# A change to a kernel

A Trainium2 kernel in Tile. Each change is traced through the code before it is run; then its result is given, and at the end why.

## The inputs

From the reference program:

~~~python
D_MODEL = 1024
BATCH = 1
SEQ = 256
DEPTH = 2
HEAD_DIM = 64
MOBA_HEADS = 8
MOBA_BLOCK = 256
MOBA_TOPK = 3
SB_HEADS = 8
MLA_HEADS = 8
MLA_Q_LORA = 256
MLA_KV_LORA = 128
MLA_NOPE = 64
MLA_ROPE = 32
MLA_V = 64
MLA_QK = MLA_NOPE + MLA_ROPE
ROPE_THETA = 500000.0
PARTIAL_ROT = HEAD_DIM // 4
Q_BLOCK = 128
D_FF = 2816
N_BRANCH = 3
BRANCH_W = 512
N_SUB = 3
EPS = 1e-6
MOBA_W = MOBA_HEADS * HEAD_DIM
SB_W = SB_HEADS * HEAD_DIM
SPLIT_1 = 3 * MOBA_W
SPLIT_2 = SPLIT_1 + 3 * SB_W
SPLIT_3 = SPLIT_2 + MLA_Q_LORA
SPLIT_4 = SPLIT_3 + MLA_KV_LORA
SPLIT_5 = SPLIT_4 + MLA_ROPE
N_IN = SPLIT_5 + N_BRANCH * D_MODEL
kernel_name = 'hybrid_moba_stickbreak_mla_macaron'
_drawn_inputs = setup_inputs
def setup_inputs(seed: int = 0) -> dict:
    key = jax.random.key(seed)
    ks = jax.random.split(key, 20)
    f32 = jnp.float32
    nrm = lambda k, shape, fan: jax.random.normal(k, shape, f32) * fan ** -0.5
    return {
        'x': jax.random.normal(ks[0], (BATCH, SEQ, D_MODEL), f32),
        'c': jax.random.normal(ks[1], (BATCH, D_MODEL), f32),
        'ada_w': 0.2 * nrm(ks[2], (DEPTH, D_MODEL, N_SUB * 3 * D_MODEL), D_MODEL),
        'ada_b': 0.01 * jax.random.normal(ks[3], (DEPTH, N_SUB * 3 * D_MODEL), f32),
        'norm_pre': 1.0 + 0.05 * jax.random.normal(ks[4], (DEPTH, N_SUB, D_MODEL), f32),
        'norm_post': 1.0 + 0.05 * jax.random.normal(ks[5], (DEPTH, N_SUB, D_MODEL), f32),
        'ffn_w_gate': nrm(ks[6], (DEPTH, 2, D_MODEL, D_FF), D_MODEL),
        'ffn_w_up': nrm(ks[7], (DEPTH, 2, D_MODEL, D_FF), D_MODEL),
        'ffn_w_down': nrm(ks[8], (DEPTH, 2, D_FF, D_MODEL), D_FF),
        'mix_w_in': nrm(ks[9], (DEPTH, D_MODEL, N_IN), D_MODEL),
        'mix_b_gate': 0.1 * jax.random.normal(ks[10], (DEPTH, N_BRANCH, D_MODEL), f32),
        'mla_q_norm': 1.0 + 0.05 * jax.random.normal(ks[11], (DEPTH, MLA_Q_LORA), f32),
        'mla_w_uq': nrm(ks[12], (DEPTH, MLA_Q_LORA, MLA_HEADS * MLA_QK), MLA_Q_LORA),
        'mla_kv_norm': 1.0 + 0.05 * jax.random.normal(ks[13], (DEPTH, MLA_KV_LORA), f32),
        'mla_w_ukv': nrm(ks[14], (DEPTH, MLA_KV_LORA, MLA_HEADS * (MLA_NOPE + MLA_V)), MLA_KV_LORA),
        'mix_w_branch': nrm(ks[15], (DEPTH, N_BRANCH, BRANCH_W, D_MODEL), BRANCH_W),
        'mix_w_out': nrm(ks[16], (DEPTH, D_MODEL, D_MODEL), D_MODEL),
    }
def setup_inputs(seed=0):
    import zlib
    import numpy as np
    out = dict(_drawn_inputs(seed))
    spreads = {}
    factors = {'mla_q_norm': 4.768}
    for name, (base, spread) in spreads.items():
        noise = np.random.default_rng([zlib.crc32(name.encode()), seed]).standard_normal(out[name].shape)
        drawn = base * np.exp(spread * noise) if base else spread * noise
        out[name] = __import__('jax').numpy.asarray(drawn.astype(out[name].dtype))
    for name, factor in factors.items():
        out[name] = (out[name] * factor).astype(out[name].dtype)
    return out
~~~

## The kernel

This version passes the check below.

~~~python
import math
from contextlib import ExitStack
import numpy as np
import concourse.bass as bass
import concourse.tile as tile
from concourse import mybir
from concourse._compat import with_exitstack
from concourse.masks import make_identity
F32 = mybir.dt.float32
F32R = mybir.dt.float32r
BF = mybir.dt.bfloat16
AF = mybir.ActivationFunctionType
OP = mybir.AluOpType
AX = mybir.AxisListType
D = 1024
S = 256
DFF = 2816
KC = D // 128
EPS = 1e-6
NEG = -1e30
@with_exitstack
def trunk(ctx, tc, x, c, vecs, ada_w, w_gate, w_up, w_down, w_in, w_uq, w_ukv, w_branch, w_out, rope, out):
    nc = tc.nc
    depth = ada_w.shape[0]
    PSUM = bass.MemoryType.PSUM
    const = ctx.enter_context(tc.tile_pool(name="const", bufs=1))
    res = ctx.enter_context(tc.tile_pool(name="res", bufs=1))
    rawp = ctx.enter_context(tc.tile_pool(name="rawp", bufs=2))
    hip = ctx.enter_context(tc.tile_pool(name="hip", bufs=6))
    lop = ctx.enter_context(tc.tile_pool(name="lop", bufs=6))
    adap = ctx.enter_context(tc.tile_pool(name="adap", bufs=2))
    small = ctx.enter_context(tc.tile_pool(name="small", bufs=2))
    psum = ctx.enter_context(tc.tile_pool(name="psum", bufs=1, space=PSUM))
    def ps(cols=S, rows=128, kind="lin"):
        t = psum.tile([128, 512], F32, name=kind, bufs={"lin": 4, "att": 3, "sum": 1}[kind])
        return t[:rows, :cols]
    ident = const.tile([128, 128], F32, name="ident")
    make_identity(nc, ident)
    identb = const.tile([128, 128], BF, name="identb")
    nc.vector.tensor_copy(identb, ident)
    onesn = {}
    for n in (D, 256, 128):
        onesn[n] = const.tile([128, 1], F32, name=f"ones{n}")
        nc.vector.memset(onesn[n], 1.0 / n)
    epst = const.tile([128, 1], F32, name="epst")
    nc.vector.memset(epst, EPS)
    scr_stack = ExitStack()
    scr = scr_stack.enter_context(tc.tile_pool(name="scr", bufs=1))
    zf = scr.tile([128, 128], F32, name="zf")
    nc.gpsimd.memset(zf, 0.0)
    mf = scr.tile([128, 128], F32, name="mf")
    nc.gpsimd.affine_select(out=mf, in_=zf, compare_op=OP.is_ge, fill=NEG, base=0,
                            pattern=[[-1, 128]], channel_multiplier=1)
    mask_qk = const.tile([128, 128], BF, name="mask_qk")
    nc.vector.tensor_copy(mask_qk, mf)
    mf2 = scr.tile([128, 128], F32, name="mf2")
    nc.gpsimd.affine_select(out=mf2, in_=zf, compare_op=OP.is_gt, fill=NEG, base=0,
                            pattern=[[1, 128]], channel_multiplier=-1)
    mask_kq = const.tile([128, 128], BF, name="mask_kq")
    nc.vector.tensor_copy(mask_kq, mf2)
    negones = const.tile([128, 128], F32, name="negones")
    nc.gpsimd.memset(negones, -1.0)
    negtri = const.tile([128, 128], F32, name="negtri")
    nc.gpsimd.affine_select(out=negtri, in_=negones, compare_op=OP.is_ge, fill=0.0, base=0,
                            pattern=[[-1, 128]], channel_multiplier=1)
    def table_after(name, *behind):
        with ExitStack() as es:
            for ins in behind:
                es.enter_context(tc.issue_after(ins.ins))
            nc.scalar.preload_act_table_set(name)
    LOG_EXP = "natural_log_exp_and_others"
    SQRT = "sqrt_and_others"
    nvec = [depth * 24, depth * 72, depth * 24, depth * 24, depth * 2, depth]
    vt = const.tile([128, sum(nvec)], F32, name="vecs")
    gpre, adab, gpost, bgate, qng, kvng = [vt[:, sum(nvec[:i]):sum(nvec[:i + 1])] for i in range(len(nvec))]
    adab = adab.rearrange("p (l n) -> p l n", l=depth)
    ropet = const.tile([128, 4, S], F32, name="ropet")
    xTt = res.tile([128, KC, S], F32, name="xT")
    xT = [xTt[:, k, :] for k in range(KC)]
    cb = const.tile([128, D], F32, name="cb")
    crow = scr.tile([1, D], F32, name="crow")
    one = scr.tile([1, 128], F32, name="one")
    nc.vector.memset(one, 1.0)
    nc.sync.dma_start(crow, c)
    for k in range(0, KC, 2):
        nc.sync.dma_start(xTt[:, k:k + 2, :], x[:, k:k + 2, :])
    nc.sync.dma_start(vt, vecs)
    for i in range(0, D, 512):
        p = ps(512)
        nc.tensor.matmul(p, one, crow[:, i:i + 512], start=True, stop=True)
        silu = nc.scalar.activation(cb[:, i:i + 512], p, AF.Silu)
    table_after(SQRT, silu)
    scr_stack.close()
    modc = const.tile([128, depth, 9, KC], F32, name="modc")
    def ada_dot(raw, l, i, k):
        nc.vector.scalar_tensor_tensor(raw, raw, 1.0, cb, op0=OP.mult, op1=OP.mult, accum_out=modc[:, l, i, k:k + 1])
    ada_todo = [(l, i, k) for l in range(depth) for i in range(9) for k in range(KC)][2 * KC:]
    ada_pos = [0]
    anchor = []
    def ada_until(l, s, part):
        n = min(24 * (3 * l + s) + int(24 * part), len(ada_todo))
        while ada_pos[0] < n:
            al, i, k = ada_todo[ada_pos[0]]
            raw = adap.tile([128, D], F32, name="ada")
            nc.sync.dma_start(raw, ada_w[al, i * D + k * 128:i * D + k * 128 + 128, :])
            with tc.issue_after(anchor[-1].ins):
                ada_dot(raw, al, i, k)
            if k == KC - 1:
                nc.vector.tensor_add(modc[:, al, i, :], modc[:, al, i, :], adab[:, al, i * KC:i * KC + KC])
            ada_pos[0] += 1
    hold = []
    def wsplit(src, kc, ncols, into=None, raws=None):
        step = max(1, min(kc, 1024 // ncols))
        src = src.rearrange("(k p) n -> p k n", p=128)
        if raws is None:
            raw = rawp.tile([128, kc, ncols], F32, name="raw")
            nc.sync.dma_start(raw, src)
            raws = [raw[:, a:min(kc, a + step), :] for a in range(0, kc, step)]
        else:
            for i, raw in enumerate(raws):
                nc.sync.dma_start(raw, src[:, i * step:(i + 1) * step, :])
        parts = []
        for a in range(0, kc, step):
            b = min(kc, a + step)
            if into is None:
                hi = hip.tile([128, b - a, ncols], F32R, name="whi")
                lo = lop.tile([128, b - a, ncols], F32R, name="wlo")
            else:
                hi, lo = [t[:, a:b, :] for t in into]
            with ExitStack() as es:
                for ins in hold:
                    es.enter_context(tc.issue_after(ins.ins))
                nc.scalar.copy(hi, raws[a // step])
                nc.vector.tensor_sub(lo, raws[a // step], hi.bitcast(F32))
            parts.append((hi, lo))
        return lambda i, k, cols=slice(None): parts[k // step][i][:, k % step, cols]
    def mm3(o, whi, wlo, ahi, alo, start, stop):
        nc.tensor.matmul(o, whi, ahi, start=start, stop=False)
        nc.tensor.matmul(o, whi, alo, start=False, stop=False)
        nc.tensor.matmul(o, wlo, ahi, start=False, stop=stop)
    def lin(o, w, wk, cols, act, ak, nk, start, stop):
        for k in range(nk):
            mm3(o, w(0, wk + k, cols), w(1, wk + k, cols), act(0, ak + k), act(1, ak + k),
                start and k == 0, stop and k == nk - 1)
    def mean_of(sqs, n, ahead=False, kind="sum"):
        t = ps(512, kind=kind)
        st = t[:, 0:2]
        for i, sq in enumerate(sqs):
            with tc.high_priority(offset=2000 if ahead and i == len(sqs) - 1 else 0):
                for h in range(2):
                    nc.tensor.matmul(st[:, h:h + 1], sq[:, h * 128:(h + 1) * 128], onesn[n],
                                     start=(i == 0 and h == 0), stop=(i == len(sqs) - 1), skip_group_check=True)
        return t
    def rstd_from(t, ahead=False):
        st = t[:, 0:2]
        with tc.high_priority(offset=2000 if ahead else 0):
            rs = small.tile([128, 2], F32, name="rs")
            ins = nc.scalar.activation(rs, st, AF.Sqrt, bias=epst)
            nc.vector.reciprocal(rs, rs)
            bc = t[:, 256:512]
            for h in range(2):
                nc.tensor.matmul(bc[:, h * 128:(h + 1) * 128], rs[:, h:h + 1].to_broadcast([128, 128]), ident,
                                 start=True, stop=True, skip_group_check=True)
        return bc, ins
    def rstd_of(sqs, n, ahead=False):
        return rstd_from(mean_of(sqs, n, ahead), ahead)
    def sum_sq(acc, src, first):
        if first:
            nc.scalar.activation(acc, src, AF.Square)
        else:
            sq = small.tile([128, S], F32, name="sq")
            nc.scalar.activation(sq, src, AF.Square)
            anchor[:] = [nc.vector.tensor_add(acc, acc, sq)]
    hTt = [res.tile([128, KC, S + 2], F32R, name=f"h{i}") for i in range(2)]
    hT = [[t[:, k, :] for k in range(KC)] for t in hTt]
    hact = lambda i, k: hT[i][k][:, :S]
    yT = res.tile([128, KC, S], F32, name="yT")
    sqp = res.tile([128, S], F32, name="sqp")
    sqx = res.tile([128, S], F32, name="sqx")
    sqm = res.tile([128, S], F32, name="sqm")
    sql = res.tile([128, S], F32, name="sql")
    def scale_col(l, s, acol, ks=slice(0, KC)):
        nc.vector.scalar_tensor_tensor(acol[:, ks], modc[:, l, 3 * s + 1, ks],
                                       1.0, gpre[:, (3 * l + s) * 8:(3 * l + s) * 8 + 8][:, ks], op0=OP.add, op1=OP.mult)
    def modulated(l, s, k, acol, rp):
        hi, lo = [t[k] for t in hT]
        t = small.tile([128, S], F32, name="pn", bufs=4)
        nc.vector.scalar_tensor_tensor(t, xT[k], acol[:, k:k + 1], rp, op0=OP.mult, op1=OP.mult)
        b = modc[:, l, 3 * s, k:k + 1]
        nc.scalar.activation(hi[:, :S], t, AF.Identity, bias=b)
        anchor[:] = [nc.vector.scalar_tensor_tensor(lo[:, :S], t, b, hi[:, :S].bitcast(F32),
                                                    op0=OP.add, op1=OP.subtract)]
    def enter(l, s, res_w, first):
        acol = small.tile([128, KC], F32, name="acol")
        scale_col(l, s, acol)
        ax, ay = small.tile([128, S], F32, name="sq"), sqx
        with tc.high_priority(offset=2000):
            nc.vector.tensor_scalar(ax, xT[0], acol[:, 0:1], None, op0=OP.mult)
            nc.vector.tensor_scalar(ay, yT[:, 0, :], acol[:, 0:1], None, op0=OP.mult)
        rs, _ = rstd_of([sqp, sqm, sql], D, True)
        bb = modc[:, l, 3 * s, :][:, :, None].to_broadcast([128, KC, 2])
        hi, lo = [t[:, :, S:S + 2] for t in hTt]
        nc.vector.tensor_copy(hi, bb)
        nc.vector.tensor_sub(lo, bb, hi.bitcast(F32))
        done = []
        for k in range(KC):
            hi, lo = hT[0][k], hT[1][k]
            with tc.high_priority(offset=2000):
                if k == 0:
                    nc.vector.tensor_mul(ay, ay, rs)
                    head = nc.vector.tensor_add(hi[:, :S], ay, ax)
                with tc.issue_after(head.ins) if k < 2 else ExitStack():
                    nc.vector.tensor_mul(yT[:, k, :], yT[:, k, :], rs)
                nc.vector.tensor_add(xT[k], xT[k], yT[:, k, :])
                if k > 0:
                    hold[:] = [nc.scalar.activation(hi[:, :S], xT[k], AF.Copy, scale=acol[:, k:k + 1])]
                last = nc.vector.scalar_tensor_tensor(lo[:, :S], xT[k], acol[:, k:k + 1], hi[:, :S].bitcast(F32),
                                               op0=OP.mult, op1=OP.subtract)
                sum_sq(sqx, xT[k], k == 0)
            order = [(t, i, j) for i, j in ((0, 0), (1, 0), (0, 1)) for t in first]
            for (p, w, cols), i, j in (order if k < KC - 1 else sorted(order, key=lambda o: first.index(o[0]))):
                done.append(nc.tensor.matmul(p, w(i, k, cols), (hi, lo)[j], start=(k == 0 and i == j == 0),
                                             stop=(k == KC - 1 and j == 1)))
        hold.append(last)
        with tc.high_priority(offset=2000):
            with tc.issue_after(done[96].ins):
                t = mean_of([sqx], D, True)
            bc, _ = rstd_from(t, True)
            rp = small.tile([128, S], F32, name="rpre", bufs=1)
            nc.scalar.copy(rp, bc)
        def finish(ks=slice(0, KC)):
            with tc.high_priority(offset=2000):
                for k in range(KC)[ks]:
                    modulated(l, s, k, acol, bc)
        return rp, finish
    def shift_col(p, scale=1.0):
        b = small.tile([128, 1], F32, name="shift", bufs=8)
        nc.vector.tensor_scalar(b, p[:, S:S + 1], scale, None, op0=OP.mult)
        return b
    def post_col(l, s, res_w):
        g = small.tile([128, KC], F32, name="gcol")
        nc.vector.scalar_tensor_tensor(g, modc[:, l, 3 * s + 2, :], 1.0,
                                       gpost[:, (3 * l + s) * 8:(3 * l + s) * 8 + 8], op0=OP.add, op1=OP.mult)
        if res_w != 1.0:
            nc.vector.tensor_scalar(g, g, res_w, None, op0=OP.mult)
        return g
    def out_tile(n, p, g):
        if n < KC - 1:
            if n < KC - 2:
                sum_sq(sqp, p, n == 0)
            else:
                nc.scalar.activation(sqm, p, AF.Square)
            nc.scalar.activation(yT[:, n, :], p, AF.Copy, scale=g[:, n:n + 1])
        else:
            nc.scalar.activation(sql, p, AF.Square)
            nc.vector.tensor_scalar(yT[:, n, :], p, g[:, n:n + 1], None, op0=OP.mult)
    NF = DFF // 128
    def ffn(l, f, s, res_w, opening=None, ahead=None):
        with ExitStack() as es:
            midp = es.enter_context(tc.tile_pool(name="mid", bufs=1))
            ftmp = es.enter_context(tc.tile_pool(name="ftmp", bufs=2))
            if opening is None:
                wdp = es.enter_context(tc.tile_pool(name="wdp", bufs=1))
            mid = [[midp.tile([128, S], F32R, name=f"mid{i}_{n}") for n in range(NF)] for i in range(2)]
            sg = {}
            last_silu = [None]
            def evac(src, n, p, r=None):
                if src == 0:
                    sg[n] = ftmp.tile([128, S], F32, name="sg", bufs=4) if r is None else yT[:, n, :]
                    if r is None:
                        last_silu[0] = nc.scalar.activation(sg[n], p[:, :S], AF.Silu)
                    else:
                        with tc.high_priority(offset=2000 if n < 3 else 0):
                            nc.vector.tensor_mul(sg[n], p[:, :S], r)
                            b = shift_col(p)
                        nc.scalar.activation(sg[n], sg[n], AF.Silu, bias=b)
                else:
                    m = ftmp.tile([128, S], F32, name="m")
                    if r is None:
                        nc.vector.tensor_mul(m, p[:, :S], sg[n])
                    else:
                        nc.vector.tensor_mul(m, p[:, :S], r)
                        nc.vector.scalar_tensor_tensor(m, m, shift_col(p), sg[n], op0=OP.add, op1=OP.mult)
                    nc.scalar.copy(mid[0][n], m)
                    anchor[:] = [nc.vector.tensor_sub(mid[1][n], m, mid[0][n].bitcast(F32))]
            W = (w_gate[l, f], w_up[l, f])
            ws = {(0, 0): ahead} if ahead else {}
            def weights(src, n):
                g, j = divmod(n - n0, 2)
                if (src, g) not in ws:
                    c0 = (n0 + 2 * g) * 128
                    ws[src, g] = wsplit(W[src][:, c0:min(c0 + 256, DFF)], KC, min(256, DFF - c0))
                return ws[src, g], slice(j * 128, j * 128 + 128)
            n0 = NO if opening else 0
            todo = [(src, n) for g in range(n0, NF, 2) for src in (0, 1) for n in range(g, min(g + 2, NF))]
            if opening is None:
                todo = ([(0, n) for n in range(6)] + [(1, n) for n in range(6)] + todo[12:])
                first = [(ps(S + 2, kind="lin" if i < 4 else "att"),) + weights(*t) for i, t in enumerate(todo[:6])]
                rp, finish = enter(l, s, res_w, first)
                evac(*todo[0], first[0][0], rp)
                finish()
                for i in range(1, 6):
                    evac(*todo[i], first[i][0], rp)
                todo = todo[6:]
            else:
                opening(W, evac)
            for i, (src, n) in enumerate(todo):
                ada_until(l, s, 0.9 * i / len(todo))
                p = ps()
                w, cols = weights(src, n)
                lin(p, w, 0, cols, hact, 0, KC, True, True)
                evac(src, n, p)
            table_after(SQRT, last_silu[0])
            mact = lambda i, k: mid[i][k]
            gc = post_col(l, s, 0.5)
            if opening is not None:
                wdp = es.enter_context(tc.tile_pool(name="wdp", bufs=1))
            for g in range(D // 256):
                pp = [ps(), ps()]
                for k0 in range(0, NF, 8):
                    kc = min(8, NF - k0)
                    w = wsplit(w_down[l, f][k0 * 128:(k0 + kc) * 128, g * 256:(g + 1) * 256], kc, 256,
                               [wdp.tile([128, kc, 256], F32R, name=f"wd{k0}_{i}") for i in range(2)] if g == 3 and k0 else None)
                    for j in range(2):
                        lin(pp[j], w, 0, slice(j * 128, (j + 1) * 128), mact, k0, kc, k0 == 0, k0 + kc == NF)
                for j in range(2):
                    out_tile(2 * g + j, pp[j], gc)
                ada_until(l, s, 1)
    def mixer(l, s, res_w):
        with ExitStack() as es:
            mp = es.enter_context(tc.tile_pool(name="mix", bufs=1))
            at = es.enter_context(tc.tile_pool(name="att", bufs=2))
            R = slice(64, 96)
            swap16 = [(i ^ 16) for i in range(32)]
            swap8 = [(i ^ 8) if i < 16 else i for i in range(32)]
            def win(c0, ncols):
                return wsplit(w_in[l][:, c0:c0 + ncols], KC, ncols)
            def rope_parts(xa, sh, shape, part, tab, mask):
                nc.vector.stream_shuffle(sh, xa, mask)
                C = ropet[part, tab, :]
                Sn = ropet[part, tab + 1, :]
                if len(shape) == 3:
                    C = C[:, None, :].to_broadcast(shape)
                    Sn = Sn[:, None, :].to_broadcast(shape)
                nc.vector.tensor_mul(sh, sh, Sn)
                nc.vector.tensor_mul(xa, xa, C)
            def rope_apply(xa, sh, shape, part, tab, mask):
                rope_parts(xa, sh, shape, part, tab, mask)
                nc.vector.tensor_add(xa, xa, sh)
            def sub_norm(src, nk, gcol, name):
                sq = small.tile([128, S], F32, name="sqs")
                for k in range(nk):
                    sum_sq(sq, src[:, k, :], k == 0)
                t = mean_of([sq], nk * 128, kind="att")
                yield
                rs, ins = rstd_from(t)
                hi = mp.tile([128, nk, S], F32R, name=name + "hi")
                lo = mp.tile([128, nk, S], F32R, name=name + "lo")
                for k in range(nk):
                    nc.vector.scalar_tensor_tensor(src[:, k, :], src[:, k, :], gcol[:, k:k + 1], rs,
                                                   op0=OP.mult, op1=OP.mult)
                    nc.scalar.copy(hi[:, k, :], src[:, k, :])
                    nc.vector.tensor_sub(lo[:, k, :], src[:, k, :], hi[:, k, :].bitcast(F32))
                yield (lambda i, k: (hi, lo)[i][:, k, :]), ins
            cols = [slice(0, 128), slice(128, 256)]
            def chunk_pieces(dst, c0, scale, done=0):
                ws = {}
                def piece(n):
                    if n // 2 not in ws:
                        ws[n // 2] = win(c0 + (n // 2) * 256, 256)
                    p = ps()
                    lin(p, ws[n // 2], 0, cols[n % 2], hact, 0, KC, True, True)
                    nc.scalar.activation(dst[:, n, :], p, AF.Copy, scale=scale)
                return [(2.6, lambda n=n: piece(n)) for n in range(done, 4)]
            def token_pieces(dst, c0):
                ws = {}
                def piece(g, t):
                    if g not in ws:
                        ws[g] = win(c0 + g * 256, 256)
                    w = ws[g]
                    p = ps()
                    ts = cols[t]
                    for k in range(KC):
                        mm3(p, hT[0][k][:, ts], hT[1][k][:, ts], w(0, k), w(1, k), k == 0, k == KC - 1)
                    nc.scalar.copy(dst[:, t, g * 256:(g + 1) * 256], p)
                return [(2.6, lambda g=g, t=t: piece(g, t)) for g in range(2) for t in range(2)]
            def gate_pieces(n, name, box):
                ws = {}
                def piece(m):
                    if m == 0:
                        box["g"] = mp.tile([128, 8, S], F32, name=name)
                    if m // 2 not in ws:
                        ws[m // 2] = win(3488 + n * D + (m // 2) * 256, 256)
                    p = ps()
                    lin(p, ws[m // 2], 0, cols[m % 2], hact, 0, KC, True, True)
                    b = 24 * l + 8 * n + m
                    nc.scalar.activation(box["g"][:, m, :], p, AF.Identity, bias=bgate[:, b:b + 1])
                    if m == KC - 1:
                        box["sig"] = nc.scalar.activation(box["g"], box["g"], AF.Sigmoid)
                        if n != 2:
                            table_after(LOG_EXP, box["sig"])
                return [(2.6, lambda m=m: piece(m)) for m in range(KC)]
            def branch_pieces(n, y, box, done=None):
                ws = {}
                def piece(m):
                    if m // 4 not in ws:
                        ws[m // 4] = wsplit(w_branch[l, n][:, (m // 4) * 512:(m // 4) * 512 + 512], 4, 512)
                    p = ps()
                    lin(p, ws[m // 4], 0, slice((m % 4) * 128, (m % 4) * 128 + 128), y["act"], 0, 4, True, True)
                    nc.vector.tensor_mul(box["g"][:, m, :], p, box["g"][:, m, :])
                    if done is not None:
                        done(m)
                return [(1.3, lambda m=m: piece(m)) for m in range(KC)]
            def weighted(y, po, wT, v, h):
                hd = slice(h * 64, h * 64 + 64)
                nc.tensor.matmul(y[po:po + 64, :], v[:, 0, hd], wT[:, 0:S], start=True, stop=False,
                                 skip_group_check=True)
                nc.tensor.matmul(y[po:po + 64, 128:S], v[:, 1, hd], wT[:, S:S + 128], start=False, stop=True,
                                 skip_group_check=True)
            def softmax_head(q, k):
                sc = ps(384, kind="att")
                nc.tensor.matmul(sc[:, 0:128], q[:, 0:128], k[:, 0:128], start=True, stop=False)
                nc.tensor.matmul(sc[:, 0:128], identb, mask_qk, start=False, stop=True)
                nc.tensor.matmul(sc[:, 128:384], q[:, 128:256], k[:, 0:256], start=True, stop=False,
                                 skip_group_check=True)
                nc.tensor.matmul(sc[:, 256:384], identb, mask_qk, start=False, stop=True, skip_group_check=True)
                nm = at.tile([128, 2], F32, name="nm", bufs=3)
                sm = at.tile([128, 2], F32, name="sm", bufs=3)
                P = at.tile([128, 384], F32, name="P", bufs=3)
                for t, cs in ((0, slice(0, 128)), (1, slice(128, 384))):
                    nc.vector.reduce_max(nm[:, t:t + 1], sc[:, cs], axis=AX.X, negate=True)
                    last_exp[0] = nc.scalar.activation(P[:, cs], sc[:, cs], AF.Exp, bias=nm[:, t:t + 1],
                                                       accum_out=sm[:, t:t + 1])
                r = at.tile([128, 2], F32, name="r", bufs=3)
                nc.vector.reciprocal(r, sm)
                for t, cs in ((0, slice(0, 128)), (1, slice(128, 384))):
                    anchor[:] = [nc.vector.tensor_scalar(P[:, cs], P[:, cs], r[:, t:t + 1], None, op0=OP.mult)]
                yield
                pt = ps(384, kind="att")
                for i in range(3):
                    nc.tensor.transpose(pt[:, i * 128:(i + 1) * 128], P[:, i * 128:(i + 1) * 128], ident)
                wT = at.tile([128, 384], F32, name="wT")
                nc.scalar.copy(wT, pt)
                yield wT
            def stick_head(q, k):
                z = ps(384, kind="att")
                nc.tensor.matmul(z[:, 0:256], k[:, 0:128], q[:, 0:256], start=True, stop=False,
                                 skip_group_check=True)
                nc.tensor.matmul(z[:, 256:384], k[:, 128:256], q[:, 128:256], start=False, stop=False,
                                 skip_group_check=True)
                nc.tensor.matmul(z[:, 0:128], identb, mask_kq, start=False, stop=False, skip_group_check=True)
                nc.tensor.matmul(z[:, 256:384], identb, mask_kq, start=False, stop=False, skip_group_check=True)
                e = at.tile([128, 384], F32, name="P", bufs=3)
                nc.scalar.activation(e, z, AF.Abs)
                nc.scalar.activation(e, e, AF.Exp, scale=-1.0)
                nc.scalar.activation(e, e, AF.Ln, bias=1.0)
                anchor[:] = [nc.vector.scalar_tensor_tensor(e, z, 0.0, e, op0=OP.max, op1=OP.add)]
                yield
                nc.tensor.matmul(z[:, 0:256], negtri, e[:, 0:256], start=False, stop=False, skip_group_check=True)
                nc.tensor.matmul(z[:, 128:256], negones, e[:, 256:384], start=False, stop=False,
                                 skip_group_check=True)
                nc.tensor.matmul(z[:, 256:384], negtri, e[:, 256:384], start=False, stop=True,
                                 skip_group_check=True)
                wT = at.tile([128, 384], F32, name="wT")
                nc.scalar.activation(wT, z, AF.Exp)
                yield wT
            last_exp = [None]
            def attend(fn, q, k, v, box, fill, lag):
                hi = mp.tile([128, 4, S], F32R, name="ybhi", bufs=2)
                lo = mp.tile([128, 4, S], F32R, name="yblo", bufs=2)
                box["act"] = lambda i, k: (hi, lo)[i][:, k, :]
                gens, wts, ys = {}, {}, {}
                NS = 9 + lag
                done, spent, total = 0, 0.0, sum(w for w, _ in fill)
                for t in range(NS):
                    h = t - lag - 1
                    if h >= 0:
                        if h % 2 == 0:
                            ys[h // 2] = ps(S, kind="sum")
                        y = ys[h // 2]
                        weighted(y, 64 * (h % 2), wts.pop(h), v, h)
                        if h % 2:
                            nc.scalar.copy(hi[:, h // 2, :], y)
                            nc.vector.tensor_sub(lo[:, h // 2, :], y, hi[:, h // 2, :].bitcast(F32))
                    if 0 <= t - lag < 8:
                        wts[t - lag] = next(gens.pop(t - lag))
                    if t < 8:
                        gens[t] = fn(q(t), k(t))
                        next(gens[t])
                    while done < len(fill) and (spent < total * (t + 1) / NS or t == NS - 1):
                        spent += fill[done][0]
                        fill[done][1]()
                        done += 1
                        progress()
            steps = [0]
            def progress():
                steps[0] += 1
                if steps[0] % 2 == 0:
                    ada_until(l, s, min(1.0, max(0, steps[0] - 14) / 54))
            wb = [win(1536 + 256 * i, 256) for i in range(3)]
            first = [(ps(S + 2, kind="lin" if i < 4 else "att"), wb[i // 2], cols[i % 2]) for i in range(6)]
            rp, finish = enter(l, s, res_w, first)
            qkb = mp.tile([128, 8, S], F32, name="km")
            vb = mp.tile([128, 2, 512], F32, name="vm")
            qka = mp.tile([128, 8, S], F32, name="qk")
            va = mp.tile([128, 2, 512], F32, name="v")
            def evac_first(i):
                p, dst, scale = first[i][0], qkb[:, i, :], 0.125 if i < 4 else 1.0
                with tc.high_priority(offset=2000 if i < 2 else 0):
                    nc.vector.tensor_mul(dst, p[:, :S], rp)
                    nc.scalar.activation(dst, dst, AF.Identity, bias=shift_col(p, scale), scale=scale)
            evac_first(0)
            finish(slice(0, 4))
            evac_first(1)
            finish(slice(4, 8))
            for i in range(2, 6):
                evac_first(i)
            for _, piece in chunk_pieces(qkb[:, 4:8], 2048, 1.0, 2):
                piece()
            cq, ckv, kr = yT[:, 0:2, :], yT[:, 2:3, :], yT[:, 3, :]
            wq, wk = win(3072, 256), win(3328, 160)
            for w, cs, dst in ((wq, cols[0], cq[:, 0, :]), (wq, cols[1], cq[:, 1, :]), (wk, cols[0], ckv[:, 0, :]),
                               (wk, slice(64, 160), kr[:96])):
                p = ps(S, dst.shape[0])
                lin(p, w, 0, cs, hact, 0, KC, True, True)
                nc.scalar.copy(dst, p)
            norms = []
            for i, (_, piece) in enumerate(token_pieces(vb, 2560)):
                piece()
                if i == 1:
                    norms = [sub_norm(cq, 2, qng[:, 2 * l:2 * l + 2], "cqn"),
                             sub_norm(ckv, 1, kvng[:, l:l + 1], "ckn")]
                    for n in norms:
                        next(n)
            (cqn, i0), (ckn, i1) = [next(n) for n in norms]
            table_after(LOG_EXP, i0, i1)
            krs = mp.tile([128, 4, S], F32, name="sh")[R, 0, :]
            rope_apply(kr[R], krs, [32, S], R, 2, swap16)
            krot = mp.tile([128, S], F32, name="krot")
            nc.vector.tensor_copy(krot[R], kr[R])
            def rope_half(qk, a):
                sh = mp.tile([128, 4, S], F32, name="sh")
                rope_apply(qk[:, 4 * a:4 * a + 4, :], sh, [128, 4, S], slice(0, 128), 0, swap8)
            qm, km, vm = yT, qkb, vb
            def up_pieces():
                ws = {}
                def w_of(name):
                    if name not in ws:
                        ws[name] = wsplit(w_uq[l], 2, 768) if name == "q" else wsplit(w_ukv[l], 1, 1024)
                    return ws[name]
                def q_up(h):
                    p = ps()
                    lin(p, w_of("q"), 0, slice(64 * h, 64 * h + 128), cqn, 0, 2, True, True)
                    for j in range(2):
                        nc.scalar.activation(qm[:64, h + j, :], p[64 * j:64 * j + 64], AF.Copy, scale=96 ** -0.5)
                def q_rot(a):
                    p = ps()
                    lin(p, w_of("q"), 0, slice(512 + 128 * a, 640 + 128 * a), cqn, 0, 2, True, True)
                    nc.scalar.activation(rot[:, a, :], p, AF.Copy, scale=96 ** -0.5)
                    if a == 1:
                        sh = mp.tile([128, 4, S], F32, name="sh")[:, 0:2, :]
                        rope_parts(rot, sh, [128, 2, S], slice(0, 128), 2, swap16)
                        for j in range(4):
                            part = slice(32 * j, 32 * j + 32)
                            nc.vector.tensor_add(qm[R].rearrange("p (a j) s -> p a j s", j=4)[:, :, j, :],
                                                 rot[part], sh[part])
                def k_up(h):
                    if h == 0:
                        nc.vector.tensor_copy(km[R], krot[R][:, None, :].to_broadcast([32, 8, S]))
                    p = ps()
                    lin(p, w_of("k"), 0, slice(64 * h, 64 * h + 128), ckn, 0, 1, True, True)
                    for j in range(2):
                        nc.scalar.copy(km[:64, h + j, :], p[64 * j:64 * j + 64])
                def v_up(t):
                    w = w_of("k")
                    vv = [w(i, 0, slice(512, 1024)) for i in range(2)]
                    p = ps(512)
                    mm3(p, ckn(0, 0)[:, cols[t]], ckn(1, 0)[:, cols[t]], vv[0], vv[1], True, True)
                    nc.scalar.copy(vm[:, t, :], p)
                rot = mp.tile([128, 2, S], F32, name="rot")
                return ([(0.65, lambda a=a: q_rot(a)) for a in range(2)]
                        + [(0.65, lambda h=h: q_up(h)) for h in range(0, 8, 2)]
                        + [(0.33, lambda h=h: k_up(h)) for h in range(0, 8, 2)]
                        + [(0.65, lambda t=t: v_up(t)) for t in range(2)])
            def of64(qk, c0):
                return lambda h: qk[64 * (h % 2):64 * (h % 2) + 64, c0 + h // 2, :]
            ga, gb, gc = {}, {}, {}
            yc, ya, yb = {}, {}, {}
            qa_p = chunk_pieces(qka[:, 0:4], 0, 0.125)
            ka_p = chunk_pieces(qka[:, 4:8], 512, 1.0)
            ropes = [(0, lambda a=a: rope_half(qka, a)) for a in range(2)]
            attend(stick_head, of64(qkb, 0), of64(qkb, 4), vb, yb,
                   qa_p + ka_p + ropes[:1] + token_pieces(va, 1024) + ropes[1:], 1)
            def add_a(m):
                nc.vector.tensor_add(gb["g"][:, m, :], gb["g"][:, m, :], ga["g"][:, m, :])
            attend(softmax_head, of64(qka, 0), of64(qka, 4), va, ya,
                   up_pieces() + gate_pieces(1, "ga", gb) + branch_pieces(1, yb, gb), 2)
            attend(softmax_head, lambda h: qm[:96, h, :], lambda h: km[:96, h, :], vm, yc,
                   gate_pieces(0, "gb", ga) + branch_pieces(0, ya, ga, add_a) + gate_pieces(2, "gb", gc), 2)
            table_after(SQRT, last_exp[0], gc["sig"])
            def add_c(m):
                g = gc["g"][:, m, :]
                nc.vector.tensor_add(g, g, gb["g"][:, m, :])
                nc.scalar.copy(hT[0][m][:, :S], g)
                nc.vector.tensor_sub(hT[1][m][:, :S], g, hT[0][m][:, :S].bitcast(F32))
            for _, piece in branch_pieces(2, yc, gc, add_c):
                piece()
            ada_until(l, s, 1)
            gcol = post_col(l, s, 1.0)
            for g in range(4):
                if g == 2:
                    ahead = wsplit(w_gate[l, 1][:, :256], KC, 256, raws=[mp.tile([128, 4, 256], F32, name=n) for n in ("v", "vm")])
                w = wsplit(w_out[l][:, g * 256:(g + 1) * 256], KC, 256,
                           [mp.tile([128, KC, 256], F32R, name=n) for n in (("ga", "gb"), ("km", "qk"))[g - 2]]
                           if g > 1 else None)
                pp = [ps(), ps()]
                for k0, nk in ((0, KC - 1), (KC - 1, 1)) if g == 0 else ((0, KC),):
                    for j in range(2):
                        lin(pp[j], w, k0, cols[j], hact, k0, nk, k0 == 0, k0 + nk == KC)
                for j in range(2):
                    out_tile(2 * g + j, pp[j], gcol)
                ada_until(l, s, 1)
        return ahead
    NO = 6
    def open_ada(k, pool):
        raw = pool.tile([128, 2, D], F32, name="oada", bufs=3)
        nc.sync.dma_start(raw, ada_w[0].rearrange("(i k p) n -> p k i n", p=128, k=KC)[:, k, 0:2, :])
        for i in range(2):
            ada_dot(raw[:, i, :], 0, i, k)
        nc.vector.tensor_add(modc[:, 0, 0:2, k], modc[:, 0, 0:2, k],
                             adab[:, 0].rearrange("p (i k) -> p i k", k=KC)[:, 0:2, k])
    def opening(W, evac):
        with tc.tile_pool(name="open", bufs=2) as op:
            with tc.high_priority(offset=2000):
                for k in range(0, KC, 2):
                    sq = yT[:, k:k + 2, :]
                    if k < 4:
                        nc.vector.tensor_mul(sq, xTt[:, k:k + 2, :], xTt[:, k:k + 2, :])
                    else:
                        nc.scalar.activation(sq, xTt[:, k:k + 2, :], AF.Square)
                    if k > 0:
                        nc.vector.tensor_add(yT[:, 0:2, :], yT[:, 0:2, :], sq)
                nc.vector.tensor_add(yT[:, 0, :], yT[:, 0, :], yT[:, 1, :])
                bc, _ = rstd_of([yT[:, 0, :]], D)
                rp = small.tile([128, S], F32, name="rpre", bufs=1)
                nc.scalar.copy(rp, bc)
            acol = small.tile([128, KC], F32, name="acol")
            banks = [ps(512, kind="lin" if j < 4 else "att") for j in range(NO)]
            def load(k):
                raw = rawp.tile([128, 2, NO * 128], F32, name="raw")
                for a in range(2):
                    nc.sync.dma_start(raw[:, a, :], W[a][k * 128:(k + 1) * 128, :NO * 128])
                parts = []
                for a in range(2):
                    hi = hip.tile([128, NO * 128], F32R, name="whi")
                    lo = lop.tile([128, NO * 128], F32R, name="wlo")
                    nc.scalar.copy(hi, raw[:, a, :])
                    nc.vector.tensor_sub(lo, raw[:, a, :], hi.bitcast(F32))
                    parts.append((hi, lo))
                return parts
            open_ada(0, op)
            parts = load(0)
            for k in range(KC):
                if k + 1 < KC:
                    ahead = load(k + 1)
                    open_ada(k + 1, op)
                with tc.high_priority(offset=2000 if k == 0 else 0):
                    scale_col(0, 0, acol, slice(k, k + 1))
                    modulated(0, 0, k, acol, rp)
                for j in range(NO):
                    for a in range(2):
                        o = banks[j][:, a * 256:(a + 1) * 256]
                        whi, wlo = [t[:, j * 128:(j + 1) * 128] for t in parts[a]]
                        last = k == KC - 1 and a == 1
                        for i, (wt, act) in enumerate(((whi, 0), (whi, 1), (wlo, 0))):
                            nc.tensor.matmul(o, wt, hact(act, k), start=(k == 0 and a == 0 and i == 0),
                                             stop=(last and i == 2), skip_group_check=True)
                parts = ahead
        nc.sync.dma_start(ropet, rope.rearrange("r p s -> p r s"))
        for j in range(NO):
            evac(0, j, banks[j][:, :256])
            evac(1, j, banks[j][:, 256:])
    for l in range(depth):
        ffn(l, 0, 0, 0.5, opening if l == 0 else None)
        ahead = mixer(l, 1, 0.5)
        ffn(l, 1, 2, 1.0, ahead=ahead)
    rs, _ = rstd_of([sqp, sqm, sql], D)
    for k in range(0, KC, 2):
        for j in range(k, k + 2):
            nc.vector.tensor_mul(yT[:, j, :], yT[:, j, :], rs)
            nc.vector.tensor_add(xT[j], xT[j], yT[:, j, :])
        nc.sync.dma_start(out[:, k:k + 2, :], xTt[:, k:k + 2, :])
def _rope_tables():
    def table(n_rot):
        inv = np.power(np.float32(500000.0), -np.arange(0, n_rot, 2, dtype=np.float32) / np.float32(n_rot))
        ang = np.arange(S, dtype=np.float32)[:, None] * inv[None, :].astype(np.float32)
        return np.cos(ang).T.astype(np.float32), np.sin(ang).T.astype(np.float32)
    r = np.zeros((4, 128, S), np.float32)
    r[0] = 1.0
    c, s = table(16)
    for h in (0, 64):
        r[0, h:h + 8] = c
        r[0, h + 8:h + 16] = c
        r[1, h:h + 8] = -s
        r[1, h + 8:h + 16] = s
    c, s = table(32)
    for h in range(0, 128, 32):
        r[2, h:h + 16] = c
        r[2, h + 16:h + 32] = c
        r[3, h:h + 16] = -s
        r[3, h + 16:h + 32] = s
    return r
def _layout(inp):
    def columns(a):
        return np.asarray(a).reshape(-1, 128)
    depth = inp['ada_w'].shape[0]
    x = np.asarray(inp['x']).reshape(S, KC, 128).transpose(2, 1, 0)
    vecs = np.concatenate([columns(inp[n]) for n in ('norm_pre', 'ada_b', 'norm_post', 'mix_b_gate',
                                                     'mla_q_norm', 'mla_kv_norm')]).T
    uq = np.asarray(inp['mla_w_uq']).reshape(depth, 256, 8, 96)
    ukv = np.asarray(inp['mla_w_ukv']).reshape(depth, 128, 8, 128)
    def parts(w):
        return np.concatenate([w[..., :64].reshape(depth, w.shape[1], -1), w[..., 64:].reshape(depth, w.shape[1], -1)],
                              axis=2)
    arrays = {'x': x, 'c': inp['c'], 'vecs': vecs, 'ada_w': np.asarray(inp['ada_w']).transpose(0, 2, 1)}
    for n in ('ffn_w_gate', 'ffn_w_up', 'ffn_w_down', 'mix_w_in'):
        arrays[n] = inp[n]
    arrays['mla_w_uq'], arrays['mla_w_ukv'] = parts(uq), parts(ukv)
    for n in ('mix_w_branch', 'mix_w_out'):
        arrays[n] = inp[n]
    arrays['rope'] = _rope_tables()
    return {n: np.ascontiguousarray(a) for n, a in arrays.items()}
def kernel(**inputs):
    import concourse.bacc as _bacc
    from concourse.bass_utils import run_bass_kernel_spmd as _run
    nc = _bacc.Bacc("TRN2", target_bir_lowering=False, num_devices=1)
    arrays, args = {}, []
    for name, a in _layout(inputs).items():
        arrays[f"in_{name}_dram"] = a
        args.append(nc.dram_tensor(f"in_{name}_dram", a.shape, mybir.dt.from_np(a.dtype), kind="ExternalInput").ap())
    args.append(nc.dram_tensor("out_0_dram", (128, KC, S), F32, kind="ExternalOutput").ap())
    with tile.TileContext(nc) as tc:
        trunk(tc, *args)
    r = _run(nc, [arrays], core_ids=[0])
    return np.ascontiguousarray(r.results[0]["out_0_dram"].transpose(2, 1, 0)).reshape(1, S, D)
~~~

## The check

Each version is built for the chip and then run in the instruction-level simulator with its race detector on. The run must end, and the outputs must be finite and agree with the reference within bounds. A version can fail by a data race, a semaphore race, a deadlock, NaN or inf, wrong values, a read of memory that it has not written, or a refusal by the build. The simulator fills memory that was never written with NaN and refuses most reads of bytes that still belong to an earlier tile. Tile gives a tile its slot at its first write; tiles of one tag take their slots in the order in which the code first writes them, while other ready work may be reordered; a deadlock over slots is found when the kernel is built.

## Change 1, to the kernel above

~~~diff
--- before.py
+++ after.py
@@ -93,7 +93,7 @@
     scr_stack.close()
     modc = const.tile([128, depth, 9, KC], F32, name="modc")
     def ada_dot(raw, l, i, k):
-        nc.vector.scalar_tensor_tensor(raw, raw, 1.0, cb, op0=OP.mult, op1=OP.mult, accum_out=modc[:, l, i, k:k + 1])
+        return nc.vector.scalar_tensor_tensor(raw, raw, 1.0, cb, op0=OP.mult, op1=OP.mult, accum_out=modc[:, l, i, k:k + 1])
     ada_todo = [(l, i, k) for l in range(depth) for i in range(9) for k in range(KC)][2 * KC:]
     ada_pos = [0]
     anchor = []
@@ -180,7 +180,7 @@
     sqm = res.tile([128, S], F32, name="sqm")
     sql = res.tile([128, S], F32, name="sql")
     def scale_col(l, s, acol, ks=slice(0, KC)):
-        nc.vector.scalar_tensor_tensor(acol[:, ks], modc[:, l, 3 * s + 1, ks],
+        return nc.vector.scalar_tensor_tensor(acol[:, ks], modc[:, l, 3 * s + 1, ks],
                                        1.0, gpre[:, (3 * l + s) * 8:(3 * l + s) * 8 + 8][:, ks], op0=OP.add, op1=OP.mult)
     def modulated(l, s, k, acol, rp):
         hi, lo = [t[k] for t in hT]
@@ -622,13 +622,6 @@
                 ada_until(l, s, 1)
         return ahead
     NO = 6
-    def open_ada(k, pool):
-        raw = pool.tile([128, 2, D], F32, name="oada", bufs=3)
-        nc.sync.dma_start(raw, ada_w[0].rearrange("(i k p) n -> p k i n", p=128, k=KC)[:, k, 0:2, :])
-        for i in range(2):
-            ada_dot(raw[:, i, :], 0, i, k)
-        nc.vector.tensor_add(modc[:, 0, 0:2, k], modc[:, 0, 0:2, k],
-                             adab[:, 0].rearrange("p (i k) -> p i k", k=KC)[:, 0:2, k])
     def opening(W, evac):
         with tc.tile_pool(name="open", bufs=2) as op:
             with tc.high_priority(offset=2000):
@@ -646,36 +639,62 @@
                 nc.scalar.copy(rp, bc)
             acol = small.tile([128, KC], F32, name="acol")
             banks = [ps(512, kind="lin" if j < 4 else "att") for j in range(NO)]
+            bias = adab[:, 0].rearrange("p (i k) -> p i k", k=KC)
             def load(k):
+                rows = slice(k * 128, (k + 1) * 128)
+                ada = [None, None]
+                for i in (1, 0):
+                    ada[i] = op.tile([128, D], F32, name=f"oada{i}", bufs=3)
+                    nc.sync.dma_start(ada[i], ada_w[0, i * D + k * 128:i * D + k * 128 + 128, :])
                 raw = rawp.tile([128, 2, NO * 128], F32, name="raw")
                 for a in range(2):
-                    nc.sync.dma_start(raw[:, a, :], W[a][k * 128:(k + 1) * 128, :NO * 128])
-                parts = []
-                for a in range(2):
-                    hi = hip.tile([128, NO * 128], F32R, name="whi")
-                    lo = lop.tile([128, NO * 128], F32R, name="wlo")
-                    nc.scalar.copy(hi, raw[:, a, :])
-                    nc.vector.tensor_sub(lo, raw[:, a, :], hi.bitcast(F32))
-                    parts.append((hi, lo))
-                return parts
-            open_ada(0, op)
-            parts = load(0)
+                    nc.sync.dma_start(raw[:, a, :], W[a][rows, :NO * 128])
+                return ada, raw
+            chain = []
+            def queue(fn, *args, **kw):
+                with tc.issue_after(chain[-1].ins) if chain else ExitStack():
+                    chain.append(fn(*args, **kw))
+            def split(raw, a):
+                hi = hip.tile([128, NO * 128], F32R, name="whi")
+                lo = lop.tile([128, NO * 128], F32R, name="wlo")
+                nc.scalar.copy(hi, raw[:, a, :])
+                queue(nc.vector.tensor_sub, lo, raw[:, a, :], hi.bitcast(F32))
+                return hi, lo
+            def low_part(k):
+                queue(nc.vector.scalar_tensor_tensor, hT[1][k][:, :S], pn[k], modc[:, 0, 0, k:k + 1],
+                      hT[0][k][:, :S].bitcast(F32), op0=OP.add, op1=OP.subtract)
+            loaded = [load(k) for k in range(2)]
+            pn = []
             for k in range(KC):
-                if k + 1 < KC:
-                    ahead = load(k + 1)
-                    open_ada(k + 1, op)
-                with tc.high_priority(offset=2000 if k == 0 else 0):
-                    scale_col(0, 0, acol, slice(k, k + 1))
-                    modulated(0, 0, k, acol, rp)
-                for j in range(NO):
-                    for a in range(2):
-                        o = banks[j][:, a * 256:(a + 1) * 256]
-                        whi, wlo = [t[:, j * 128:(j + 1) * 128] for t in parts[a]]
-                        last = k == KC - 1 and a == 1
-                        for i, (wt, act) in enumerate(((whi, 0), (whi, 1), (wlo, 0))):
-                            nc.tensor.matmul(o, wt, hact(act, k), start=(k == 0 and a == 0 and i == 0),
-                                             stop=(last and i == 2), skip_group_check=True)
-                parts = ahead
+                if 0 < k < KC - 1:
+                    loaded.append(load(k + 1))
+                ada, raw = loaded[k]
+                for i in (1, 0):
+                    queue(ada_dot, ada[i], 0, i, k)
+                if k > 0:
+                    low_part(k - 1)
+                queue(nc.vector.tensor_add, modc[:, 0, 0:2, k], modc[:, 0, 0:2, k], bias[:, 0:2, k])
+                if k > 0:
+                    parts = [split(raw, 0)]
+                queue(scale_col, 0, 0, acol, slice(k, k + 1))
+                if k > 0:
+                    parts.append(split(raw, 1))
+                pn.append(small.tile([128, S], F32, name="pn", bufs=4))
+                queue(nc.vector.scalar_tensor_tensor, pn[k], xT[k], acol[:, k:k + 1], rp, op0=OP.mult, op1=OP.mult)
+                hi, lo = [t[k][:, :S] for t in hT]
+                nc.scalar.activation(hi, pn[k], AF.Identity, bias=modc[:, 0, 0, k:k + 1])
+                if k == 0:
+                    parts = [split(raw, a) for a in range(2)]
+                if k == KC - 1:
+                    low_part(k)
+                ops = [(i, j, a) for i in range(3) for j in range(NO) for a in range(2)]
+                if k == KC - 1:
+                    ops.sort(key=lambda o: o[1:])
+                for i, j, a in ops:
+                    nc.tensor.matmul(banks[j][:, a * 256:(a + 1) * 256], parts[a][i == 1][:, j * 128:(j + 1) * 128],
+                                     (hi, hi, lo)[i], start=(k == 0 and a == 0 and i == 0),
+                                     stop=(k == KC - 1 and a == 1 and i == 2), skip_group_check=True)
+            anchor[:] = chain[-1:]
         nc.sync.dma_start(ropet, rope.rearrange("r p s -> p r s"))
         for j in range(NO):
             evac(0, j, banks[j][:, :256])
~~~

### Trace

1. Hunks in order.
 - `ada_dot` and `scale_col` now return their instruction. Operands are unchanged.
 - `open_ada` is removed. It held the two dots per k, the bias add into `modc[:, 0, 0:2, k]`, and the tag `oada` with 3 slots of [128, 2, D].
 - `opening`: `load(k)` now only starts DMAs, into `oada1`, `oada0` (3 slots each of [128, D]) and `raw` (2 slots).
 - New `chain`/`queue` puts an `issue_after` edge between successive Vector instructions.
 - New `split` fills `whi`/`wlo`. New `low_part(k)` writes `hT[1][k][:, :S]` from `pn[k]`, `modc` and `hT[0][k]`.
 - The loop body drops `modulated` and calls the pieces separately. The matmul order becomes i outermost, then j, then a, with a sort at the last k. `anchor` is set to the last chain entry.

2. Returned values. `queue` needs `chain[-1].ins`. `tensor_sub`, `tensor_add` and `scalar_tensor_tensor` results are already used with `.ins` through `anchor` in the printed code, and `ada_dot` and `scale_col` return such results. `enter` ignores the return of `scale_col`. This closes.

3. Space. Old `oada`: 3 × 2 × 1024 × 4 = 24576 bytes per partition. New: two tags × 3 × 4096 = 24576 bytes. `raw` stays at 2 × 1536 × 4, and `pn` stays at 4 slots of 1024 bytes under the same pool and name. There is no growth.

4. Slots of the DMA tiles. `load(0)` and `load(1)` run before the loop; nothing is added at k=0, and k=1..6 load 2..7. Does `loaded[k]` always exist? At k=1 `loaded` has 3 entries, and at k=7 it has 8. `raw` of load 2 takes the slot of load 0, whose readers are the splits at k=0, already traced. `oada1`/`oada0` of load 3 (k=2) take the slots of load 0, read by the dots at k=0. No wait points forward, so no slot cycle arises here.

5. Slots of `whi`/`wlo`. Two tiles per k with 6 slots: the pair at k=3 reuses the pair of k=0, whose readers are the matmuls of k=0. The Vector chain at k=3 can wait on those matmuls. Whether those matmuls depend on something later in the chain turns on `lo`, taken up next.

6. Operands of the matmuls. `ops` yields i = 0, 1, 2. The moving operand is `(hi, hi, lo)[i]`, with `hi, lo = [t[k][:, :S] for t in hTt-derived hT]`, and the stationary operand is `parts[a][i == 1]`. So i=0 is whi·hi, i=1 is wlo·hi and i=2 is whi·lo. That is the full set of three products. The i=2 matmul at trip k reads `hT[1][k][:, :S]`.

7. Who writes `hT[1][k]` before that read? By hand:
 - k=0: dots for i=1, 0; `if k > 0: low_part(k - 1)` is skipped; bias add; `scale_col`; `pn[0]`; the activation writes `hT[0][0]`; both splits; `if k == KC - 1` is false. Then the matmuls run, and the twelve with i=2 read `hT[1][0]`. No line so far has written it.
 - k=1: after the dots, `low_part(0)` writes `hT[1][0]`, which is later in the code than its reads. The matmuls of this trip read `hT[1][1]`, whose writer is `low_part(1)` in trip 2.
 - k=4: `low_part(3)` is traced, while the matmuls read `hT[1][4]`, written in trip 5.
 - k=7: `low_part(6)`, then `if k == KC - 1: low_part(k)` writes `hT[1][7]` before the matmuls. Only this trip is in order.

8. Could an earlier line have filled `hT[1]`? The tile `h1` belongs to `res`. Its writers are `modulated` and `enter` (called in `ffn` only under `if opening is None`, and in `mixer`), `add_c`, and now `low_part`. The first `ffn` call takes `opening`, so neither `enter` nor `modulated` has run. The old loop called `modulated(0, 0, k, acol, rp)` ahead of the matmuls of the same k. That write is gone from its place.

9. Could the scheduler place `low_part(0)` ahead of the matmuls? Dependencies follow trace order: the matmuls at k=0 are earlier accesses of `hT[1][0]`, and `low_part(0)` is a write after those reads, so it has to wait for them. Reordering among ready work cannot turn this into a read after the write. The read is of bytes without a producer on every schedule, and of a tile that has not even had its first write.

10. Form of the failure. The simulator fills such bytes with NaN, and `h1` gets its slot only at `low_part(0)`, which stands after the read. The direct event is a read of never-written memory. Two other forms are conceivable: NaN reported through PSUM, or, if the slot is demanded at the read, a cycle between the matmul (needing the slot) and `low_part(0)` (waiting for the matmul). The printed lines do not decide between them; the read before write is common to all.

11. PSUM flags. At k=0, op (0, j, 0) has start and clears the bank of j. Then (0, j, 1) finds clear bits in columns 256:512 and overwrites, as the Trainium skill's PSUM page describes for `first_mm` over a whole 2 KiB bank. Later ops accumulate. At k=7 the stable sort by (j, a) keeps i ascending, and the stop lands on (2, j, 1), the last op of each bank. Six banks are open, one group each, so none clears another.

12. `modc` and `acol`. The dots write `modc[:, 0, 1, k]` and `modc[:, 0, 0, k]`, the bias add reads both, and `scale_col` reads column 1 after it. The activation bias reads column 0 after it. These are in order. `pn[k-1]` is still live when `low_part(k - 1)` reads it: four slots, and the fifth tile comes at k=4, after `low_part(3)`. This closes.

13. Weighing. Slots, space, flags, `modc` and operand legality hold. The deferral of the low half by one trip, without deferring the matmuls that consume it, does not: seven of the eight chunks are read before they are written, beginning with `hT[1][0]` at k=0. The forecast is a failure by a read of never-written memory, with a slot deadlock or NaN as less likely reports of the same fault.

Verdict before the run: it reads memory that it has not written, or goes out of bounds (chance of passing: 3 in 100).

### Result

The version read memory that it had not written, or went out of bounds.

~~~text
RuntimeError: Attempt to read data for sbuf tensor h1_138 (id: 27) accessed memory that's uninitialized
~~~

## Trying a fix

Step 7 found this fault. `h1_138` in the message is the tile `h1` behind `hT[1]`, so the uninitialized read is that of the `i=2` matmuls. Holding them back one trip, with their `parts`, supplies the missing producer and keeps the deferred `low_part`.

~~~diff
--- before.py
+++ after.py
@@ -665,5 +665,5 @@
                       hT[0][k][:, :S].bitcast(F32), op0=OP.add, op1=OP.subtract)
             loaded = [load(k) for k in range(2)]
-            pn = []
+            pn, held = [], []
             for k in range(KC):
                 if 0 < k < KC - 1:
@@ -688,11 +688,14 @@
                 if k == KC - 1:
                     low_part(k)
-                ops = [(i, j, a) for i in range(3) for j in range(NO) for a in range(2)]
+                held.append(parts)
+                turns = [(k - 1, 2)] if k > 0 else []
+                turns += [(k, i) for i in range(3 if k == KC - 1 else 2)]
+                ops = [(m, i, j, a) for m, i in turns for j in range(NO) for a in range(2)]
                 if k == KC - 1:
-                    ops.sort(key=lambda o: o[1:])
-                for i, j, a in ops:
-                    nc.tensor.matmul(banks[j][:, a * 256:(a + 1) * 256], parts[a][i == 1][:, j * 128:(j + 1) * 128],
-                                     (hi, hi, lo)[i], start=(k == 0 and a == 0 and i == 0),
-                                     stop=(k == KC - 1 and a == 1 and i == 2), skip_group_check=True)
+                    ops.sort(key=lambda o: o[2:])
+                for m, i, j, a in ops:
+                    nc.tensor.matmul(banks[j][:, a * 256:(a + 1) * 256], held[m][a][i == 1][:, j * 128:(j + 1) * 128],
+                                     hact(i // 2, m), start=(m == 0 and a == 0 and i == 0),
+                                     stop=(m == KC - 1 and a == 1 and i == 2), skip_group_check=True)
             anchor[:] = chain[-1:]
         nc.sync.dma_start(ropet, rope.rearrange("r p s -> p r s"))
~~~

Each `i=2` matmul now follows the `low_part` of its own chunk, and all 288 matmuls remain. The new cost is a longer life for `whi`: the pair of k=0 is last read in trip 1, before its slots are reused at k=3, so six slots suffice. The stable sort keeps each bank's stop last. No space is added. The remaining risk is an ordering conflict in the Vector chain that the first fault hid. Chance of passing: 88 in 100.

The patched version passed the check.

The pass confirms that the products now meet written chunks and that the longer-held weights fit their slots; the patched version was not run on a chip. The patch cures the fault and keeps `low_part` one trip late for chunks 0 to 6. In trip 7 the low-half products of k=6 are sorted in with those of k=7. Calling `low_part(k)` before the matmuls of every trip would be another place to mend, but drops the deferral.

## Why change 1 failed

Tile takes dependencies in code order, so a read needs a write that is traced before it; a later write waits for the read and cannot feed it. Before the change, `modulated(0, 0, k, acol, rp)` wrote both halves of a chunk ahead of its products.

By the code, a chip would be harmed as well (not run): the low-half products of seven of the eight chunks would read bytes into which no earlier instruction had put the low half.

The trace in hindsight. The forecast was right, and by the real cause. Step 7 decided it, by walking trips 0, 1, 4 and 7, and steps 8 and 9 closed the escapes of an earlier writer and of reordering. One false quotation stands in step 6: "for t in hTt-derived hT"; the printed line reads `hi, lo = [t[k][:, :S] for t in hT]`, and the conclusion is unaffected. The figure for `raw` in step 3 is that of the tiles in `opening`; the tag is shared with `wsplit`, whose tiles of [128, 8, 256] make each of the two slots 8192 bytes, and there is still no growth. Step 10 left three forms open; the message settles it as an uninitialized read, not a slot deadlock or NaN reported through PSUM. The pass of the patched version bears out steps 3, 4, 11 and 12 as far as the check reaches. For step 5 it adds that the `whi` tiles of k=0, now read until trip 1, still come free before k=3.

To carry over. When a change moves a write to a later place in the code, list every read that needs its value, in a loop for the first, a middle and the last trip, and check that each is traced after the write. Tile keeps the code order of a read and a later write and will not move the write ahead.
